# A change to a kernel

A Trainium2 kernel in raw Bass. Each change is traced through the code before it is run; then its result is given, and at the end why.

## The inputs

From the reference program:

~~~python
D_MODEL = 1024
BATCH = 1
SEQ = 1024
DEPTH = 1
SSM_WIDTH = D_MODEL // 2
SSM_GROUP = 16
SSM_GROUPS = SSM_WIDTH // SSM_GROUP
SSM_STATE = 64
N_HEADS = 8
HEAD_DIM = 64
ATTN_WIDTH = N_HEADS * HEAD_DIM
KV_DIM = HEAD_DIM
IDX_HEADS = 4
IDX_DIM = 64
INDEX_TOPK = 256
Q_BLOCK = 128
N_BRANCH = 2
D_FF = -(-8 * D_MODEL // (3 * 256)) * 256
RMS_EPS = 1e-6
DT_MIN = 1e-3
DT_MAX = 1e-1
IN_SIZES = (SSM_WIDTH, ATTN_WIDTH, KV_DIM, KV_DIM, IDX_HEADS * IDX_DIM, IDX_DIM, IDX_HEADS, N_BRANCH * D_MODEL)
IN_COLS = sum(IN_SIZES)
IN_SPLITS = tuple(int(s) for s in np.cumsum(IN_SIZES)[:-1])
DEPTH_2 = 2
SSD_HEAD_DIM = 64
SSD_WIDTH = D_MODEL
SSD_HEADS = SSD_WIDTH // SSD_HEAD_DIM
SSD_GROUPS = 4
SSD_STATE = 128
SSD_CONV = 4
SSD_CHUNK = 128
SSD_CONV_CH = SSD_WIDTH + 2 * SSD_GROUPS * SSD_STATE
DA_QK_DIM = 64
DA_V_DIM = 128
DA_HEADS = D_MODEL // DA_V_DIM
DA_QK_WIDTH = DA_HEADS * 2 * DA_QK_DIM
DA_WIDTH = DA_HEADS * DA_V_DIM
REL_BUCKETS = 32
REL_MAX_DIST = 128
def setup_inputs(seed=0):
    out = dict(first_inputs(seed))
    for name, value in second_inputs(seed + 1).items():
        if name != "x":
            out[name + "_2"] = value
    return out
def setup_inputs(seed=0):
    import zlib
    import numpy as np
    out = dict(_drawn_inputs(seed))
    spreads = {}
    factors = {'norm1_g': 3.127,
     'A_re': 8.0,
     'B_re': 3.105,
     'B_im': 3.172,
     'C_re': 3.15,
     'C_im': 3.205,
     'b_glu': 8.0,
     'q_norm_g': 8.0,
     'k_norm_g': 8.0,
     'idx_k_norm_g': 6.019}
    for name, (base, spread) in spreads.items():
        noise = np.random.default_rng([zlib.crc32(name.encode()), seed]).standard_normal(out[name].shape)
        drawn = base * np.exp(spread * noise) if base else spread * noise
        out[name] = __import__('jax').numpy.asarray(drawn.astype(out[name].dtype))
    for name, factor in factors.items():
        out[name] = (out[name] * factor).astype(out[name].dtype)
    return out
~~~

## The kernel

This version passes the check below. Parts that the changes do not touch are left out, as marked.

~~~python
from contextlib import ExitStack
import numpy as np
import concourse.bass as bass
from concourse import mybir
from concourse.alu_op_type import AluOpType as ALU
F32 = mybir.dt.float32
F32R = mybir.dt.float32r
U32 = mybir.dt.uint32
ACT = mybir.ActivationFunctionType
AX = mybir.AxisListType
P = 128
L = 1024
D = 1024
TT = L // P
KD = D // P
NC = 512
EPS = 1e-6
DMA = 16
HUGE = 1e30
class Place:
    left = []
    def __init__(self, nc, tag):
        self.nc, self.tag, self.ctx, self.signals, self.numbers = nc, tag, ExitStack(), ExitStack(), []
        self.cleared = []
# ... lines 25 to 43 left out
        for first, end in runs:
            eng.sem_clear(range(first, end))
        self.cleared, Place.left = self.cleared + Place.left, []
    def sb(self, name, shape, dt=F32, side="left"):
        return self.ctx.enter_context(self.nc.sbuf_tensor(f"{self.tag}_{name}", shape, dt, side=side))
    def ps(self, name, shape, dt=F32):
        return self.ctx.enter_context(self.nc.psum_tensor(f"{self.tag}_{name}", shape, dt))
    def sem(self, name):
        sem = self.signals.enter_context(self.nc.semaphore(f"{self.tag}_{name}"))
        self.numbers.append(sem.num)
        return sem
# ... lines 55 to 57 left out
    def __init__(self, eng, sem):
        self.eng, self.sem, self.base, self.n = eng, sem, 0, 0
# ... lines 60 to 69 left out
        self.base, self.n = self.start + r * per, 0
    def end(self, turns):
        assert self.n == self.per, (self.n, self.per)
        self.base, self.n = self.start + turns * self.per, 0
# ... lines 74 to 94 left out
        zero = pl.sem("zeroed")
# ... lines 96 to 105 left out
    def __init__(self, pl, cols, loads, raw=None):
        self.raw = pl.sb("first_raw", [P, KD, cols]) if raw is None else raw
        self.ws = pl.sb("first_ws", [P, 2, KD, cols], F32R)
        self.loads, self.cols = loads, cols
        assert sum(src.shape[1] for src in loads) == cols
    def load(self, eng, sem):
        at = 0
# ... lines 113 to 117 left out
    def __init__(self, nc, tag, AT, W, n=2, room=None, shared=None):
        self.n, self.AT, self.W = n, AT, W
        self.spare_sa, self.spare_sw = [], []
        self.place = pl = Place(nc, tag).__enter__()
        if room is None:
            self.a = pl.sb("a", [P, 2, NC], side="right") if shared is None else shared.a
            self.w = pl.sb("w", [P, 2, D], side="right") if shared is None else shared.w
            self.sa = [pl.sb(f"sa{i}", [P, 2, NC], F32R, side="right") for i in range(n)]
            self.sw = [pl.sb(f"sw{i}", [P, 2, D], F32R, side="right") for i in range(n)]
        else:
            rounded, self.w, self.a = room
            flat = rounded[:, :, :, :].rearrange("p a k l -> p (a k l)")
            self.sa = [flat[:, 6 * i * NC:(6 * i + 2) * NC].rearrange("p (a n) -> p a n", a=2) for i in range(n)]
            self.sw = [flat[:, (6 * i + 2) * NC:(6 * i + 6) * NC].rearrange("p (a n) -> p a n", a=2) for i in range(n)]
        self.loaded = [pl.sem(f"item_loaded{i}") for i in range(n)]
        self.rounded = pl.sem("item_rounded")
        self.split = pl.sem("item_split")
# ... lines 135 to 152 left out
    def __init__(self, AT, W, place, raw_a, raw_w, flat):
        self.n, self.AT, self.W = len(raw_a), AT, W
        self.ahead, self.early = [], 0
        self.place, self.flat = place, flat
        self.a, self.w = raw_a, raw_w
        n = self.n
        self.sa = [flat[:, i * D:(i + 1) * D].rearrange("p (a n) -> p a n", a=2) for i in range(n)]
        self.sw = [flat[:, (n + i) * D:(n + i + 1) * D].rearrange("p (a n) -> p a n", a=2) for i in range(n)]
        self.loaded = [place.sem(f"item_loaded{i}") for i in range(n)]
        self.rounded = place.sem("item_rounded")
        self.split = place.sem("item_split")
# ... lines 164 to 200 left out
KH = KD // 2
# ... lines 202 to 213 left out
    def __init__(self, pl, begun, following, loads, chunks):
        self.B = {n: pl.sb(f"X_{n}", [P, 2, KH, NC], F32R) for n in ("B22", "T1", "T2")}
        self.rest = pl.sb("X_B21_rest", [P, KH, NC], F32R)
        self.following = following
        self.more_sa = [pl.sb(f"sa{i}", [P, 2, NC], F32R) for i in range(1, 3)]
        self.more_sw = [pl.sb(f"sw{i}", [P, 2, D], F32R) for i in range(1, 3)]
        self.sa, self.sw = begun.sa + self.more_sa, begun.sw + self.more_sw
        self.raw = pl.sb("raw", [P, KD, 2 * P])
        self.sums = pl.sb("sums", [P, len(SUMS), KH, P])
        self.slots = [pl.sb(f"ws{i}", [P, 2, KH, P], F32R) for i in range(self.RING - 1)]
        self.slots.insert(2, self.more_sa[1][:, :, :].rearrange("p a (k n) -> p a k n", k=KH))
        self.y = pl.sb("y", [P, TT, D])
        self.second = begun.w[:, :, :].rearrange("p a n -> p (a n)").rearrange("p (k n) -> p k n", k=KD)
        self.third = self.y[:, 0:2, :].rearrange("p a n -> p (a n)").rearrange("p (k n) -> p k n", k=KD)
        self.w_ld = [pl.sem(f"chunk_loaded{s}") for s in range(2)]
        self.loads, self.order = loads, product_order(chunks)
# ... lines 230 to 264 left out
        gc = pl.sb("gc", [P, KD])
        pT = pl.ps("pT", [P, KD, NC])
# ... lines 267 to 358 left out
S_J = S_GROUPS // 2
# ... lines 360 to 362 left out
S_E, S_CP = 2 * S_J * S_C, 2 * S_J * (S_T + 1) * S_CH
class StateSpace:
    def __init__(self, pl, late, src):
        self.src = src
        self.BC = pl.sb("s_BC", [P, 4, S_J, S_CH])
        self.Bn, self.Cn = self.BC[:, 0:2, :, :], self.BC[:, 2:4, :, :]
        self.cB = late.sb("s_cB", [P, 2, S_J, S_CH], side="right")
        self.wide = late.sb("s_wide", [P, S_CP], side="right")
        self.Wn = late.sb("s_Wn", [P, 2, S_J, S_T, S_CH], side="right")
        self.E = self.wide[:, 0:S_E].rearrange("p (a j c) -> p a j c", a=2, c=S_C)
        self.CP = self.wide[:, :].rearrange("p (a j k q) -> p a j k q", a=2, j=S_J, q=S_CH)
        self.half = S_J * S_C // 2
        self.t = pl.sb("s_t", [P, 2, self.half + S_J * S_CH])
        self.small = pl.sb("s_small", [P, 28, S_J])
        names = ["ar", "ai", "ldt", "dt", "x", "y", "k", "r", "h", "sn", "cs", "em1", "mag", "tmp", "tmp2",
                 "den", "nr", "cr", "ci", "v", "e", "m8", "ur", "ui", "vr", "vi", "n2"]
        self.at = {n: self.small[:, i, :] for i, n in enumerate(names)}
        self.PW = pl.sb("s_PW", [P, 2, S_T + 1, S_J])
        self.loaded = pl.sem("s_parameters_loaded")
        self.loads = 2
# ... lines 383 to 402 left out
    def __init__(self, place, gains):
        self.gains, self.place = gains, place
        self.raw = place.sb("first_raw", [P, KD, NC], side="right")
        self.stage = place.sb("stage", [P, 4, NC], side="right")
        self.gain = place.sb("gc", [P, 8], side="right")
        flat = self.raw[:, :, :].rearrange("p k n -> p (k n)")
        self.rows = [flat[:, t * self.WIDTH:(t + 1) * self.WIDTH] for t in range(self.EARLY)]
        self.ones = place.sem("gains_set")
        self.g_ld = place.sem("gains_loaded")
        self.ld = [place.sem(f"rows_loaded{t}") for t in range(TT)]
        self.out_st = [place.sem(f"projection_stored{b}") for b in range(4)]
        self.cp_st = place.sem("outputs_stored")
# ... lines 415 to 430 left out
def first_projection(nc, tag, XT, segments, pre, ss, kept, head, p1):
    G, B = 8, 4
    chunks = []
    for seg in segments:
        width = min(NC, seg[0].shape[1])
# ... lines 436 to 438 left out
    at, PW, cB, CP, Wn, E = ss.at, ss.PW, ss.cB, ss.CP, ss.Wn, ss.E
# ... lines 440 to 445 left out
        acc = pl.ps("acc", [P, B, NC])
# ... lines 447 to 636 left out
def reduce_blocks(nc, tag, AT, W, TW, res, out, g, begun, spare, long, short, turns=None, XT=None, pre=None, after=(), sums_stored=(), room=None, banks=None):
# ... lines 638 to 660 left out
    with Place(nc, tag) as pl:
# ... lines 662 to 668 left out
            gc = pl.sb("gc", [P, KD])
# ... lines 670 to 680 left out
        acc = pl.ps("acc", [P, 2, HT, NC]) if banks is None else banks[:, :, :].rearrange("p (b t) n -> p b t n", b=2)
# ... lines 682 to 979 left out
def reduce_tokens_seven(nc, tag, AT, W, res, out, g, begun, turns, X7, W_next, merged):
# ... lines 981 to 985 left out
    with Place(nc, tag) as pl:
# ... lines 987 to 991 left out
        acc = pl.ps("acc", [P, HT, 2, NC])
        pT = acc[:, :, :, :].rearrange("p t h n -> p (t h) n")
# ... lines 994 to 1008 left out
        gc = pl.sb("gc", [P, KD])
# ... lines 1010 to 1221 left out
def swiglu_up(nc, tag, X7, Wg, Wu, hT, begun, outputs):
    chunks = Wg.shape[1] // P
    order = X7.order
    at = {key: i for i, key in enumerate(order)}
# ... lines 1226 to 1230 left out
    with Place(nc, tag) as pl:
        ws, w_ld, feature = X7.slots, X7.w_ld, X7.feature
        p1, u2, u3, gate0 = (pl.sb(n, [P, NC]) for n in ("p1", "u2", "u3", "gate0"))
        up1, gate1 = (X7.y[:, 2, q * NC:(q + 1) * NC] for q in range(2))
        blocks = [(W, TW, k) for W, TW in outputs for k in range(W.shape[0] // P // 2)]
        room = [X7.y[:, 3 + 2 * s:5 + 2 * s, :].rearrange("p a n -> p (a n)").rearrange("p (a n) -> p a n", a=4) for s in range(2)]
# ... lines 1237 to 1239 left out
        acc = pl.ps("acc", [P, 2, 3, NC])
# ... lines 1241 to 1497 left out
def merge_branches(nc, tag, ysT, yaT, Ws, Wa, gT, mT, begun, first_raw, ahead, heads_stored):
    KS = 4
    G = 2 * KD
    with Place(nc, tag) as pl:
# ... lines 1502 to 1507 left out
        acc = pl.ps("acc", [P, 4, 2, NC])
# ... lines 1509 to 1512 left out
        first = pl.sem("first_branch_summed")
# ... lines 1514 to 1518 left out
        with nc.Block(no_gpsimd_drain=True) as block:
            @block.sync
            def _(sp):
                for i, (t, _, b, k) in enumerate(src):
                    if i < len(ahead):
                        continue
                    if i == 2 * KS:
                        for stored, value in heads_stored:
                            sp.wait_ge(stored, value)
# ... lines 1528 to 1561 left out
            def _(dve):
                for i, (_, t, b, k) in enumerate(src):
                    dve.wait_ge(rounded, i + 1)
                    if i == 0:
                        for stored, value in heads_stored:
                            dve.wait_ge(stored, value)
                    dve.tensor_tensor(t[:, b, 1, k], raw[:, i % 2, k], t[:, b, 0, k].bitcast(F32), ALU.subtract).then_inc(split, 1)
                for i in range(G):
# ... lines 1570 to 1574 left out
                    dve.tensor_tensor(part[:, s, :, :], acc[:, i % 4, :, :], g[:, s, :, :], ALU.mult).then_inc(gated, 1)
# ... lines 1576 to 1598 left out
A_H, A_D = 8, 64
I_H = 4
TOPK = 256
Q0, K0, V0, QI0, KI0, WI0 = 512, 1024, 1088, 1152, 1408, 1472
GONE = -3e38
# ... lines 1604 to 1610 stand in the diff
    with Place(nc, tag) as pl:
        late_rows = pl.sb("row", [P, TT - head.EARLY, head.WIDTH])
        head.rows += [late_rows[:, i, :] for i in range(TT - head.EARLY)]
        xs = pl.sb("xs", [P, 2, 8, P])
        sq = pl.sb("sq", [P, 2, NH, A_D])
        st = pl.sb("st", [P, 2, 4, NH])
        stage = pl.sb("stage", [P, B, NC])
        pT = pl.ps("pT", [P, 2, 8, P])
        acc = pl.ps("acc", [P, B, NC])
        row, ld, gc = head.rows, head.ld, head.gain
# ... lines 1621 to 1624 left out
        copied = pl.sem("raw_columns_copied")
        kept_v = pl.sem("values_copied")
        inv = pl.sem("inverse_ready")
        scaled = pl.sem("rows_scaled")
# ... lines 1629 to 1634 stand in the diff
        out_st = [pl.sem(f"scan_stored{b}") for b in range(B)]
        with nc.Block(no_gpsimd_drain=True) as block:
            @block.sync
            def _(sp):
                def store(i):
                    n, b = i // 2, i % B
                    sp.wait_ge(moved, i + 1)
                    if i % 2 == 0:
                        sp.dma_start(kept["WT"][:, n * NC:(n + 1) * NC], stage[:, b, :]).then_inc(out_st[b], DMA)
                    else:
                        g = 8 * (n // 2) + n % 2
                        sp.dma_start(kept["K"][:, g:g + 7:2, :], stage[0:S_CH, b, :].rearrange("p (g m) -> p g m", m=P)).then_inc(out_st[b], DMA)
                for t in range(head.EARLY, TT):
# ... lines 1648 to 1650 left out
                head.wait_stores(sp, 3 * TT)
# ... lines 1652 to 1654 left out
            def _(pool):
                pl.clear_left(pool)
                pool.memset(V[:, :, A_D:2 * A_D], 1.0).then_inc(ones, 1)
                pool.wait_ge(ones, 1)
                for t in range(TT):
                    s = t % 2
                    pool.wait_ge(ld[t], DMA)
                    if t >= 2:
                        pool.wait_ge(turned, t - 1)
                    pool.tensor_copy(xs[:, s, 5:7, :], row[t][:, QI0 - Q0:KI0 - Q0].rearrange("p (a b) -> p a b", b=P)).then_inc(copied, 1)
# ... lines 1665 to 1670 stand in the diff
                def squares(t):
                    s = t % 2
                    act.wait_ge(ld[t], DMA)
                    if t >= 2:
                        act.wait_ge(mean, t - 1)
                    for q0, n, c in ((0, A_H, 0), (A_H, 1, K0 - Q0), (A_H + 1, 1, KI0 - Q0)):
                        v = row[t][:, c:c + n * A_D].rearrange("p (h d) -> p h d", d=A_D)
# ... lines 1678 to 1682 left out
                def move(i):
# ... lines 1684 to 1687 left out
                    if i % 2 == 0:
                        act.activation(stage[:, b, :], acc[:, b, :], ACT.Copy).then_inc(moved, 1)
                    else:
                        act.activation(stage[0:S_CH, b, :], acc[0:S_CH, b, :], ACT.Copy).then_inc(moved, 1)
                def features(t):
                    act.wait_ge(turned, t + 1)
                    if t == 0:
                        act.wait_ge(head.g_ld, 12 * DMA)
# ... lines 1696 to 1711 left out
            def _(dve):
                link = Link(dve, chain)
                def mean_of(t):
# ... lines 1715 to 1717 left out
                    dve.tensor_scalar(st[:, s, 1, :], st[:, s, 0, :], 1.0 / A_D, EPS, ALU.mult, ALU.add).then_inc(mean, 1)
                def scale(t):
# ... lines 1720 to 1725 left out
                    for q0, n, c, o in ((0, A_H, 0, 0), (A_H, 1, K0 - Q0, 4), (A_H, 1, K0 - Q0, 4.5),
                                        (A_H + 1, 1, KI0 - Q0, 7), (A_H + 1, 1, KI0 - Q0, 7.5)):
                        dst = xs[:, s, :, :].rearrange("p a b -> p (a b)")[:, int(o * P):int(o * P) + n * A_D]
                        last = dve.tensor_tensor(dst.rearrange("p (h d) -> p h d", d=A_D),
                                                 row[t][:, c:c + n * A_D].rearrange("p (h d) -> p h d", d=A_D),
                                                 st[:, s, 3, q0:q0 + n].unsqueeze(2).to_broadcast([P, n, A_D]), ALU.mult)
                    last.then_inc(scaled, 1)
                def features(t):
# ... lines 1734 to 1741 stand in the diff
                    scale(t)
# ... lines 1743 to 1748 stand in the diff
                    n, b = i // 2, i % B
                    if i >= B:
                        pe.wait_ge(moved, i - B + 1)
                    for q in range(4):
                        if i % 2 == 0:
                            mm = pe.transpose(acc[:, b, q * P:(q + 1) * P],
                                              ss.Wn[:, n // 4, (n % 4) * 4 + q, :, :].rearrange("p s q -> p (s q)"), ident[:, :])
                            continue
                        j, rows = 4 * (n // 2) + q, slice((n % 2) * S_N, (n % 2 + 1) * S_N)
                        for c in range(2):
                            mm = pe.matmul(acc[0:S_CH, b, q * P:(q + 1) * P], ss.cB[rows, c, j, :], ss.CP[rows, c, j, 0:S_T, :],
# ... lines 1760 to 1763 left out
                for t in range(TT):
                    pe.wait_ge(scaled, t + 1)
                    pe.wait_ge(copied, t + 1)
# ... lines 1767 to 1772 stand in the diff
                    if t + 1 < TT:
                        scan_group(2 * t + 2)
                        scan_group(2 * t + 3)
SEARCH_BITS = 31
def search_constants():
    by_act = [qb >= TT - 2 for qb in range(TOPK // P, TT)]
    width = [(qb + 1) * P for qb in range(TOPK // P, TT)]
    bits = [1 << (SEARCH_BITS - 1 - i) for i in range(SEARCH_BITS)]
    plus = [1 << 31 if a else 0 for a in by_act]
# ... lines 1782 to 1788 stand in the diff
    blocks = list(range(FIRST, TT))
    NB = len(blocks)
    ON_ACT = (NB - 2, NB - 1)
    ON_DVE = tuple(range(NB - 2))
    width = [(qb + 1) * P for qb in blocks]
    start = [sum(width[:b]) for b in range(NB)]
    ROUNDS = SEARCH_BITS + 1
    NCONST = SEARCH_BITS + 3 * NB
    Wv = Wg.rearrange("(k p) n -> p k n", p=P)
    def evicted_after(i):
        return max(0, min(chunks * G, int((4.1 * (i + 1) + 3) / 5.5)))
    with Place(nc, tag) as pl:
        rel = pl.sb("rel", [P, I_H, L])
# ... lines 1802 to 1807 left out
        acc = pl.ps("acc", [P, 2, 2, NC])
# ... lines 1809 to 1825 left out
        zeroed = pl.sem("zeroed")
        causal = pl.sem("causal_made")
# ... lines 1828 to 1841 left out
        with nc.Block(no_gpsimd_drain=True) as block:
            @block.sync
            def _(sp):
# ... lines 1845 to 1848 left out
                sp.dma_start(const[:, :], constants.partition_broadcast(P)).then_inc(c_ld, DMA)
                for c in range(chunks):
                    for g in range(G):
# ... lines 1852 to 1856 left out
                        sp.dma_start(gT[c * CW + (g // 2) * P:c * CW + (g // 2 + 1) * P, (g % 2) * NC:(g % 2 + 1) * NC],
                                     stage[:, i % B, :]).then_inc(out_st[i % B], DMA)
                        if i == 0:
                            sp.wait_ge(ready, NB * I_H)
                            for dst, src, sem in following[1:]:
                                sp.dma_start(dst, src, allow_slow_non_contiguous=True).then_inc(sem, DMA)
                        if c == chunks - 1 and g == 0:
                            sp.wait_ge(split, KD * chunks)
                            for dst, src, sem in following[:1]:
                                sp.dma_start(dst, src).then_inc(sem, DMA)
            @block.tensor
            def _(pe):
# ... lines 1869 to 1881 stand in the diff
                    pe.wait_ge(split, KD * (c + 1))
                    for g in range(G):
                        i, m, h = c * G + g, g // 2, g % 2
                        if i >= B:
                            pe.wait_ge(moved, i - B + 1)
                        split_product(pe, g_acc[:, i % B, :], lambda p, k: ws[:, s, p, k, m * P:(m + 1) * P],
                                      lambda p, k: XT[:, p, k, h * NC:(h + 1) * NC], range(KD)).then_inc(summed, 1)
            @block.scalar
            def _(act):
# ... lines 1891 to 1895 left out
                for b in range(NB):
                    for h in range(I_H):
                        act.wait_ge(ready, b * I_H + h + 1)
                        if b:
                            act.wait_ge(used, (b - 1) * I_H + h + 1)
                        act.activation(rel[:, h, 0:width[b]], acc[:, h % 2, :, :].rearrange("p a b -> p (a b)")[:, 0:width[b]],
                                       ACT.Relu).then_inc(relu, 1)
                done = 0
                for i in range(ROUNDS):
                    act.wait_ge(probed, i + 1)
                    for b in ON_ACT:
                        act.activation(junk(b), scores(b), ACT.Sign, bias=probe.bitcast(F32)[:, b:b + 1],
                                       accum_out=found[:, b:b + 1]).then_inc(counted, 1)
                    while done < evicted_after(i):
                        evict(done)
                        done += 1
# ... lines 1912 to 1918 stand in the diff
                    done += 1
                mask(0)
                evict(done)
                mask(1)
# ... lines 1923 to 1929 left out
            def _(dve):
                link = Link(dve, chain)
                link(dve.memset(word[:, :, :], 0))
                for b in range(NB):
                    for h in range(I_H):
                        dve.wait_ge(relu, b * I_H + h + 1)
# ... lines 1936 to 1938 left out
                        else:
                            dve.wait_ge(used, b * I_H + h)
# ... lines 1941 to 1944 left out
                for i in range(ROUNDS):
                    if i == 0:
                        dve.tensor_copy(probe, value).then_inc(probed, 1)
                    else:
                        dve.tensor_tensor(probe, value, bits[:, i - 1:i].to_broadcast([P, NB]), ALU.bitwise_xor).then_inc(probed, 1)
# ... lines 1950 to 1954 left out
                    dve.wait_ge(counted, (i + 1) * len(ON_ACT))
# ... lines 1956 to 1980 left out
                for j in range(NB):
                    b, tie, upto = tail(j)
# ... lines 1983 to 1990 left out
                    dve.scalar_tensor_tensor(upto, scores(b), limit[:, b:b + 1], tie, ALU.is_gt, ALU.add).then_inc(chosen, 1)
                dve.wait_ge(masked, NB)
            @block.gpsimd
            def _(pool):
                pl.clear_left(pool)
                def split_chunk(c):
# ... lines 1997 to 2003 left out
                        pool.tensor_tensor(ws[:, s, 1], w[:, s], ws[:, s, 0].bitcast(F32), ALU.subtract).then_inc(split, KD)
                        return
                    for k in range(KD):
                        if k % 2 == 0:
# ... lines 2008 to 2021 stand in the diff
                    pool.affine_select(out=d, in_=d, compare_op=ALU.is_ge, fill=UNSEEN, base=0, pattern=[[-1, P]],
# ... lines 2023 to 2028 stand in the diff
                    b, tie, _ = tail(j)
                    if j >= 2:
                        pool.wait_ge(chosen, j - 1)
                    pool.tensor_scalar(tie, scores(b), level.bitcast(F32)[:, b:b + 1], None, ALU.is_equal).then_inc(tied, 1)
    return [(out_st[b], chunks * G // B * DMA) for b in range(B)]
class ScanStart:
    def __init__(self, place, F, p1, prm, kept):
        self.room = place.sb("scan_inputs", [P, 4 * L])
        self.uc = self.room[:, :].rearrange("c (s f) -> c s f", s=S_T)
        self.skip, self.m8, self.bias = F[:, 7, 0:S_W], F[:, 7, S_W:S_W + S_J], F[:, 7, S_W + S_J:S_W + S_J + 4]
        self.uc_ld, self.m8_ld, self.skip_ld, self.bias_ld = (
            place.sem(n) for n in ("inputs_loaded", "radius_loaded", "skip_loaded", "mix_bias_loaded"))
        self.loads = [(self.uc, p1[:, 0:S_W].rearrange("(c s) f -> c s f", s=S_T), self.uc_ld),
                      (self.m8, kept["m8"], self.m8_ld),
                      (self.skip, prm["D_skip"].partition_broadcast(P), self.skip_ld),
                      (self.bias, prm["b_glu"].rearrange("(k p) -> p k", p=P), self.bias_ld)]
def attend_and_scan(nc, tag, F, V, M, ident, yT, p1, prm, kept, ysT, W_ssm, ahead, gates_stored, begun):
# ... lines 2046 to 2065 left out
    with Place(nc, tag) as pl:
        X = pl.sb("X", [P, 2, 2, L], F32R)
        K = pl.sb("K", [P, 2, L], F32R)
        S = pl.sb("S", [P, 3, L])
        E = pl.sb("E", [P, 2, L])
# ... lines 2071 to 2078 left out
        acc = pl.ps("acc", [P, 4, P])
# ... lines 2080 to 2095 left out
        CP = s_wide[:, :].rearrange("p (e a j n) -> p a e j n", e=2, a=2, n=P)
# ... lines 2097 to 2130 left out
        zeroed = pl.sem("kernels_zeroed")
# ... lines 2132 to 2148 left out
        with nc.Block(no_gpsimd_drain=True) as block:
            @block.sync
            def _(sp):
                for stored, value in gates_stored:
                    sp.wait_ge(stored, value)
                sp.dma_start(WT, kept["WT"].rearrange("p (a j n) -> p a j n", a=2, n=P)).then_inc(wt_ld, DMA)
# ... lines 2155 to 2157 left out
                sp.wait_ge(zeroed, 1)
                for s in range(S_T):
                    sp.dma_start(MTa[s * S_CH:(s + 1) * S_CH, :, s * S_CH:P],
                                 kept["K"][:, 0:S_GROUPS // 2, 0:P - s * S_CH]).then_inc(mta_ld, DMA)
# ... lines 2162 to 2170 left out
                sp.wait_ge(zeroed, 2)
# ... lines 2172 to 2190 left out
            def _(pool):
# ... lines 2192 to 2201 left out
                wr, wi, er, ei = w[:, 0, j, :], w[:, 1, j, :], decay[:, 0, 1], decay[:, 1, 1]
# ... lines 2203 to 2243 left out
                for n in range(ITEMS + 2):
# ... lines 2245 to 2248 left out
                    if n == ZERO_AT:
                        pool.wait_ge(scanned, 1)
                        pool.memset(z[:, :, 0:HALF], 0.0).then_inc(zeroed, 1)
                        pool.wait_ge(zeroed, 2)
# ... lines 2253 to 2375 left out
            def _(dve):
                link = Link(dve, scan)
                def mask(n):
                    qb, a = n % N // 2, n % 2
                    wide = (qb + 1) * P
                    dve.wait_ge(dots, n + 1)
# ... lines 2382 to 2388 stand in the diff
                    dve.wait_ge(o_out, q + 1)
                    if q >= BY_LOGS:
                        dve.reciprocal(part[:, q % 2, :], part[:, q % 2, :]).then_inc(inv, 1)
# ... lines 2392 to 2394 left out
                def scan_states():
# ... lines 2396 to 2398 left out
                    j = slice(0, S_J // 2)
                    wr, wi, er, ei = w[:, 0, j, :], w[:, 1, j, :], decay[:, 0, 0], decay[:, 1, 0]
# ... lines 2401 to 2421 left out
                    for q in range(2):
                        zf = z[:, q, HALF:2 * HALF]
                        dve.tensor_tensor_scan(zf, F[:, 4, :], zf, 0.0, ALU.mult, ALU.add).then_inc(scans_run, 1)
# ... lines 2425 to 2478 left out
                def lower_half(half):
                    cols = slice(half * NC, (half + 1) * NC)
                    dve.wait_ge(k_hi, half + 1)
                    dve.tensor_tensor(K[:, 1, cols], F[:, 4, cols], K[:, 0, cols].bitcast(F32), ALU.subtract).then_inc(k_split, 1)
                    dve.wait_ge(x_hi, half + 1)
                    for a in range(2):
                        dve.tensor_tensor(X[A_D:P, 0, a, cols], F[a * A_D:(a + 1) * A_D, 0, cols],
                                          X[a * A_D:(a + 1) * A_D, 0, a, cols].bitcast(F32), ALU.subtract).then_inc(x_split, 1)
                def lower_queries(h):
                    dve.wait_ge(x_hi, h + 2)
                    for a in range(2):
                        dve.tensor_tensor(X[A_D:P, h % 2, a, :], F[a * A_D:(a + 1) * A_D, h, :],
                                          X[a * A_D:(a + 1) * A_D, h % 2, a, :].bitcast(F32), ALU.subtract).then_inc(x_split, 1)
# ... lines 2492 to 2522 left out
            def _(act):
# ... lines 2524 to 2534 left out
                def exps(n):
                    qb, a = n % N // 2, n % 2
                    wide = (qb + 1) * P
# ... lines 2538 to 2614 left out
BUCKETS, MAX_DIST = 32, 128
# ... lines 2616 to 2623 left out
def even_inputs(nc, tag, XT, pre, rest, Wx, Wqk, qkT, Wdt, cw, cb, ident, bcT, xbt, rel_bias, one_hot, skew, far, lam, lam_src, mixer):
    G, B = 8, 4
    chunks = [(W, dst, func, i * NC) for W, dst, func in rest for i in range(W.shape[1] // NC)]
    NA = len(chunks) * G
# ... lines 2628 to 2635 left out
    at = {key: i for i, key in enumerate(order)}
    R = 5
    FEATURES = X2 // P
    with Place(nc, tag) as pl:
# ... lines 2640 to 2656 left out
        wide = t[0:BUCKETS + 1, 1, :, :]
# ... lines 2658 to 2668 left out
        blocks = {"B11": XT[:, :, 0:KH, 0:NC], "B21": XT[:, :, KH:KD, 0:NC], "B12": XT[:, :, 0:KH, NC:L], "B22": XT[:, :, KH:KD, NC:L],
                  "T1": pre.ws[:, :, 0:KH, :], "T2": pre.ws[:, :, KH:KD, :], "T3": ws[1][:, :, 0:KH, :], "T4": ws[1][:, :, KH:KD, :]}
        p1, u2, u3 = (stage[:, q, :] for q in range(3))
# ... lines 2672 to 2675 left out
        rows = bank[:, 6:8, :]
        pT = bank[:, 6:8, :].rearrange("p b (k n) -> p (b k) n", n=P)
# ... lines 2678 to 2690 left out
        kept = pl.sem("tokens_moved")
# ... lines 2692 to 3172 left out
    stored = {"rows": [(out_st[b], NA // B * DMA) for b in range(B)],
# ... lines 3174 to 3176 left out
class MixerStart:
    def __init__(self, nc, tag, dt_bias, A_log, D_skip, early, xbt, bcT):
        self.early, self.xbt, self.bcT = early, xbt, bcT
        self.first_b_c = early[:, 0:2 * G2 * P].rearrange("p (g l) -> p g l", g=2 * G2)
        self.first_inputs = early[:, 2 * G2 * P:2 * G2 * P + XB2]
        self.place = pl = Place(nc, tag).__enter__()
        self.parameters = ((0, dt_bias), (1, A_log), (3, D_skip))
        self.tri, self.ones = (pl.sb(n, [P, P], side="right") for n in ("tri", "ones"))
        self.hidden, self.unit = (pl.sb(n, [P, P], F32R, side="right") for n in ("hidden", "unit"))
        self.pr = pl.sb("pr", [P, 6, TT, H2], side="right")
        self.v = pl.sb("v", [P, 3, TT, H2], side="right")
        self.hd = pl.sb("hd", [P, 4, H2], side="right")
        self.loaded = pl.sem("parameters_loaded")
        self.bc_ld = pl.sem("first_b_c_loaded")
        self.x_ld = pl.sem("first_inputs_loaded")
        self.masks = pl.sem("masks_made")
        self.chain = pl.sem("dve")
        self.argument = pl.sem("argument_ready")
        self.exps = pl.sem("exponentials_ready")
        self.steps = pl.sem("decays_ready")
        self.sums = pl.sem("sums_ready")
        self.flat = [self.pr[:, k, :, :].rearrange("p c h -> p (c h)") for k in range(6)]
        self.work = [self.v[:, k, :, :].rearrange("p c h -> p (c h)") for k in range(3)]
# ... lines 3200 to 3205 left out
    def make_masks(self, pool, ident):
# ... lines 3207 to 3211 left out
        for t, fill in ((self.tri[:, :], 0.0), (neg, -HUGE)):
            pool.affine_select(out=t, in_=t, compare_op=ALU.is_ge, fill=fill, base=0,
                               pattern=[[1, P]], channel_multiplier=-1).then_inc(self.masks, 1)
# ... lines 3215 to 3261 left out
class AttentionStart:
    def __init__(self, nc, tag, qkT, vg, skew):
        self.qkT, self.vg, self.skew = qkT, vg, skew
        self.place = pl = Place(nc, tag).__enter__()
        self.near = pl.sb("near", [P, D_H, NEAR], side="right")
        self.X = pl.sb("X", [P, 2, 6, L], F32R, side="right")
        self.VG = [pl.sb("VG0", [P, 2, TT, D_V], side="right")]
        self.near_ld = pl.sem("near_loaded")
        self.x_ld = [pl.store_sem(f"parts_loaded{s}") for s in range(2)]
        self.v_ld = [pl.sem(f"values_loaded{s}") for s in range(2)]
        self.g_ld = [pl.sem(f"gates_loaded{s}") for s in range(2)]
# ... lines 3273 to 3314 left out
        wide = pl.sb("wide", [P, X2])
# ... lines 3316 to 3319 left out
        pT = pl.ps("pT", [P, 4, P])
# ... lines 3321 to 3608 left out
def diff_attend(nc, tag, start, far, lam, subln, ident, flip, yT, begun, banks, features_stored):
    N = 2 * TT
    WEIGHT_STEP = 3
    with Place(nc, tag) as pl:
# ... lines 3613 to 3617 left out
        S = pl.sb("S", [P, 2, 2, L])
        E = pl.sb("E", [P, 2, 2, L])
        W = pl.sb("W", [P, 2, L])
# ... lines 3621 to 3647 left out
        kept = pl.sem("output_kept")
# ... lines 3649 to 3658 left out
        zeroed = pl.sem("flip_zeroed")
        flipped = pl.sem("flip_made")
        def heads(eng, body):
            for h in range(D_H):
                body(h, h % 2, h // 2, h == 0, h == D_H - 1)
        with nc.Block(no_gpsimd_drain=True) as block:
# ... lines 3665 to 3680 left out
            def _(pool):
# ... lines 3682 to 3692 left out
                pool.affine_select(out=flip[:, :], in_=flip[:, :], compare_op=ALU.not_equal, fill=1.0,
                                   base=1 - P, pattern=[[1, P]], channel_multiplier=1).then_inc(flipped, 1)
# ... lines 3695 to 3918 left out
R_H, R_D = 16, 128
# ... lines 3920 to 3934 left out
def odd_recurrence(nc, tag, XT, W, lower, masks, norm_w, ident, yT, pre, begun, KE, banks):
    C = TT
# ... lines 3937 to 3965 left out
    with Place(nc, tag) as pl:
# ... lines 3967 to 3973 left out
        F = pl.sb("F", [P, 3, L])
        V = pl.sb("V", [P, 2, C, R_D])
        G = pl.sb("G", [P, 2, C, R_D])
# ... lines 3977 to 3980 left out
        AT = pl.sb("AT", [P, 2, C, P])
# ... lines 3982 to 3987 left out
        acc, pA, pO = banks[:, 0:2, :], banks[:, 2:4, :], banks[:, 5:7, :]
# ... lines 3989 to 3992 left out
        zeroed = pl.sem("zeroed")
# ... lines 3994 to 4009 left out
        at = pl.sem("weights_taken")
# ... lines 4011 to 4042 left out
        with nc.Block(no_gpsimd_drain=True) as block:
# ... lines 4044 to 4248 left out
            def _(act):
# ... lines 4250 to 4280 left out
                def step(n, j):
# ... lines 4282 to 4304 left out
                    if Pn and j == 4:
# ... lines 4306 to 4310 left out
                        act.activation(F[:, h % 3, :], F[:, h % 3, :], ACT.Sigmoid).then_inc(sg, 1)
# ... lines 4312 to 4314 left out
                    if Pn and j == 5:
# ... lines 4316 to 4319 left out
                        act.activation(BB[:, sb, :], F[:, (n + 1) % 3, :], ACT.Ln).then_inc(lf, 1)
# ... lines 4321 to 4339 left out
            def _(pool):
# ... lines 4341 to 4350 left out
                def begin():
                    pool.memset(AT[:], 0.0).then_inc(zeroed, 1)
                    pool.memset(ones[:, :], 1.0).then_inc(zeroed, 1)
# ... lines 4354 to 4396 left out
def build_program(nc, a, out):
    def scratch(name, *shape):
        return nc.dram_tensor(name, shape, F32, kind="Internal").ap()
    p1 = scratch("first_projection", L, WI0 + I_H)
    kept = {"E": scratch("scan_decays", P, S_E), "m8": scratch("scan_radius", P, S_J), "CP": scratch("scan_out", P, S_CP),
            "WT": scratch("scan_in", P, 2 * S_J * P), "K": scratch("scan_kernels", S_CH, S_GROUPS, P)}
    gT = scratch("gates", 2 * D, L)
# ... lines 4404 to 4407 left out
    qkT = tuple(nc.dram_tensor(n, (2 * D, L), F32R, kind="Internal").ap() for n in ("q_k_hi", "q_k_lo"))
# ... lines 4409 to 4411 left out
    TW = [scratch(f"weight_sums_{n}", a[n].shape[1] // 2, 4 * NC) for n in ("w_ffn_down", "even_w_out_2", "odd_w_out_2")]
    Place.left = []
    with ExitStack() as ctx:
        ident = ctx.enter_context(nc.sbuf_tensor("ident", [P, P], F32))
# ... lines 4416 to 4418 left out
        with ExitStack() as first:
            XT = first.enter_context(nc.sbuf_tensor("l0_XT", [P, 2, KD, L], F32R, side="right"))
            late = Place(nc, "l0s").__enter__()
            head = HeadRows(late, (a["q_norm_g"][0], a["k_norm_g"][0], a["idx_k_norm_g"][0]))
            with Place(nc, "l0w") as pw:
                pre = FirstChunk(pw, NC, [w[:, NC:2 * NC]], head.raw)
                ss = StateSpace(pw, late, a["s_parameters"])
                input_norm(nc, "l0_norm", a["x"][0], a["norm1_g"][0], XT, ident, pre, ss, head.stage)
                first_projection(nc, "in", XT, ((w[:, NC:2 * NC], p1[:, NC:2 * NC], False, ACT.Copy),
                                                (w[:, 2 * NC:WI0 + I_H], p1[:, 2 * NC:WI0 + I_H], False, ACT.Copy),
                                                (w[:, 0:NC], p1[:, 0:NC], False, ACT.Copy)), pre,
                                 ss, kept, head, p1)
            merge_place = Place(nc, "merge_first").__enter__()
            F = merge_place.sb("F", [P, 8, L])
# ... lines 4433 to 4443 stand in the diff
                heads_stored = attend_and_scan(nc, "aa", F, V, M, ident, yaT, p1, s5, kept, ysT, a["w_proj_ssm"][0], ahead,
                                               gates_stored, scan)
        begun = FirstItems(nc, "out1_first", mT, a["w_out"][0], 1)
        merged = merge_branches(nc, "merge", ysT, yaT, a["w_proj_ssm"][0], a["w_proj_attn"][0], gT, mT, begun, F, ahead, heads_stored)
# ... lines 4448 to 4450 left out
        following = FirstTiles(hT, a["w_ffn_down"][0], down_place, tiles_of(begun.a[:, :, :].rearrange("p a n -> p (a n)")) + raw_w[3:],
                               raw_w[:3], down_place.sb("split", [P, 6 * D], F32R, side="right"))
        with Place(nc, "ffn") as pl:
            chunks = a["w_ffn_gate"].shape[2] // P
            X7 = SevenProducts(pl, begun, following, [a[n][0][:, 0:P] for n in ("w_ffn_gate", "w_ffn_up")], chunks)
# ... lines 4456 to 4458 left out
            stored, sums_stored = swiglu_up(nc, "up", X7, a["w_ffn_gate"][0], a["w_ffn_up"][0], hT, begun,
# ... lines 4460 to 4466 left out
        first_loads = early.sb("first", [P, 2 * G2 * P + XB2])
        with Place(nc, "l1_room") as pl:
            room = tiles_of(pl.sb("tiles", [P, 56 * NC]))
        with Place(nc, "l1") as pl:
            XT = pl.sb("XT", [P, 2, KD, L], F32R)
# ... lines 4472 to 4492 left out
        with Place(nc, "l2_room") as pl:
            room = tiles_of(pl.sb("tiles", [P, 44 * NC]))
        begun.look_ahead(out2_place, zip(room[0:5], room[5:10]))
        banks = ctx.enter_context(nc.psum_tensor("banks", [P, 8, NC], F32))
        stored = diff_attend(nc, "da", attention, far, lam, a["subln_w_2"][0], ident, flip, yT[X2:X2 + D, :], begun, banks,
# ... lines 4498 to 4500 left out
        with Place(nc, "l2") as pl:
            XT = pl.sb("XT", [P, 2, KD, L], F32R)
# ... lines 4503 to 4513 left out
            stored = odd_recurrence(nc, "hg", XT, o, a["hgrn_lower_bounds_2"], a["level_masks"], a["hgrn_norm_w_2"][0], ident,
# ... lines 4515 to 4527 left out
    rows = [arrays.pop(n).reshape(S_J, P).T for n in ("A_re", "A_im")]
# ... lines 4529 to 4543 left out
~~~

## The check

Each version is built for the chip and then run in the instruction-level simulator with its race detector on. The run must end, and the outputs must be finite and agree with the reference within bounds. A version can fail by a data race, a semaphore race, a deadlock, NaN or inf, wrong values, a read of memory that it has not written, or a refusal by the build. The simulator fills memory that was never written with NaN and refuses most reads of bytes that still belong to an earlier tile.

## Change 1, to the kernel above

~~~diff
--- before.py
+++ after.py
@@ -1604,7 +1604,22 @@
 UNSEEN = -1e37
 def mask_at(qb):
     return P * (qb * (qb + 1) // 2)
-def sparse_prepare(nc, tag, p1, head, F, V, wi, ident, ss, kept):
+MASK_CUT = 5
+def mask_of(M, qb, n, skip=0):
+    first = mask_at(qb) + skip
+    return M[0][:, first:first + n] if qb < MASK_CUT else M[1][:, first - mask_at(MASK_CUT):first - mask_at(MASK_CUT) + n]
+class FullHeads:
+    FIRST = TOPK // P
+    def __init__(self, F, room):
+        n = L - self.FIRST * P
+        self.even = F[:, 5:7, self.FIRST * P:L]
+        self.odd = room[:, 0:2 * n].rearrange("p (a t) -> p a t", a=2)
+    def block(self, h, qb):
+        return (self.even, self.odd)[h % 2][:, h // 2, (qb - self.FIRST) * P:(qb - self.FIRST + 1) * P]
+    def write_rows(self, odd, qb):
+        rows = slice(A_D, P) if odd else slice(0, A_D)
+        return (self.even, self.odd)[odd][rows, :, (qb - self.FIRST) * P:(qb - self.FIRST + 1) * P]
+def sparse_prepare(nc, tag, p1, head, F, V, wi, heads, ident, ss, kept):
     NH = A_H + 2
     B = 4
     ON_ACT = 4
@@ -1629,6 +1644,8 @@
         turned = pl.sem("rows_transposed")
         stored = pl.sem("features_stored")
         stored_act = pl.sem("first_features_stored")
+        stored_q = pl.sem("index_heads_stored")
+        cleared = pl.sem("other_rows_zeroed")
         chain = pl.sem("dve")
         made = pl.sem("scan_group_made")
         moved = pl.sem("scan_group_moved")
@@ -1665,6 +1682,12 @@
                     pool.tensor_copy(V[:, t:t + 1, 0:A_D], row[t][:, V0 - Q0:QI0 - Q0].unsqueeze(1))
                     pool.tensor_scalar(wi[:, t, :], row[t][:, WI0 - Q0:WI0 - Q0 + I_H], I_H ** -0.5 * A_D ** -0.5, None,
                                        ALU.mult).then_inc(kept_v, 1)
+                    if t == 1:
+                        pool.wait_ge(kept_v, 2)
+                        pool.memset(heads.even[A_D:P, :, :], 0.0).then_inc(cleared, 1)
+                        pool.wait_ge(cleared, 1)
+                        pool.memset(heads.odd[0:A_D, :, :], 0.0).then_inc(cleared, 1)
+                        pool.wait_ge(cleared, 2)
                 pool.wait_ge(kept_v, TT)
             @block.scalar
             def _(act):
@@ -1734,8 +1757,12 @@
                     dve.wait_ge(turned, t + 1)
                     if t == 0:
                         dve.wait_ge(head.g_ld, 12 * DMA)
-                    dve.tensor_tensor(F[:, ON_ACT:8, t * P:(t + 1) * P], pT[:, t % 2, ON_ACT:8, :],
-                                      gc[:, ON_ACT:8].unsqueeze(2).to_broadcast([P, 8 - ON_ACT, P]), ALU.mult).then_inc(stored, 1)
+                    if t >= heads.FIRST:
+                        for odd in range(2):
+                            rows = slice(odd * A_D, (odd + 1) * A_D)
+                            dve.tensor_copy(heads.write_rows(odd, t), pT[rows, t % 2, 5:7, :]).then_inc(stored_q, 1)
+                    dve.tensor_tensor(F[:, ON_ACT:8:3, t * P:(t + 1) * P], pT[:, t % 2, ON_ACT:8:3, :],
+                                      gc[:, ON_ACT:8:3].unsqueeze(2).to_broadcast([P, 2, P]), ALU.mult).then_inc(stored, 1)
                 mean_of(0)
                 mean_of(1)
                 for t in range(TT):
@@ -1743,6 +1770,7 @@
                     if t + 2 < TT:
                         mean_of(t + 2)
                     features(t)
+                dve.wait_ge(stored_q, 2 * (TT - heads.FIRST))
             @block.tensor
             def _(pe):
                 def scan_group(i):
@@ -1767,6 +1795,8 @@
                     if t >= 2:
                         pe.wait_ge(stored, t - 1)
                         pe.wait_ge(stored_act, t - 1)
+                    if t - 2 >= heads.FIRST:
+                        pe.wait_ge(stored_q, 2 * (t - 1 - heads.FIRST))
                     for k in range(8):
                         last = pe.transpose(pT[:, t % 2, k, :], xs[:, t % 2, k, :], ident[:, :])
                     last.then_inc(turned, 1)
@@ -1782,7 +1812,7 @@
     minus = [p ^ 0xFFFFFFFF for p in plus]
     least = np.array([2 * TOPK - w if a else TOPK for a, w in zip(by_act, width)], np.float32).view(np.uint32)
     return np.array(bits + plus + minus + [int(x) for x in least], np.uint32)
-def masks_and_gates(nc, tag, F, wi, M, XT, Wg, gT, constants, w, following):
+def masks_and_gates(nc, tag, F, wi, heads, M, XT, Wg, gT, constants, w, following):
     FIRST = TOPK // P
     CW, G, B = 2 * P, 4, 4
     chunks = Wg.shape[1] // CW
@@ -1869,13 +1899,12 @@
                 for b in range(NB):
                     qb = blocks[b]
                     for h in range(I_H):
-                        rows, s, i = slice((h % 2) * A_D, (h % 2 + 1) * A_D), h % 2, b * I_H + h
+                        s, i = h % 2, b * I_H + h
                         if i >= 2:
                             pe.wait_ge(relu, i - 1)
                         for c in range(0, (qb + 1) * P, NC):
                             n = min(NC, (qb + 1) * P - c)
-                            mm = pe.matmul(acc[:, s, c // NC, 0:n], F[rows, 5 + h // 2, qb * P:(qb + 1) * P],
-                                           F[rows, 7, c:c + n], start=True, stop=True)
+                            mm = pe.matmul(acc[:, s, c // NC, 0:n], heads.block(h, qb), F[:, 7, c:c + n], start=True, stop=True)
                         mm.then_inc(ready, 1)
                 for c in range(chunks):
                     s = c % 2
@@ -1912,7 +1941,7 @@
                 def mask(j):
                     b, _, upto = tail(j)
                     act.wait_ge(chosen, j + 1)
-                    act.activation(M[:, mask_at(blocks[b]):mask_at(blocks[b]) + width[b]], upto, ACT.Copy,
+                    act.activation(mask_of(M, blocks[b], width[b]), upto, ACT.Copy,
                                    scale=HUGE, bias=-HUGE).then_inc(masked, 1)
                 while done < chunks * G - 3:
                     evict(done)
@@ -2008,14 +2037,7 @@
                             pool.wait_ge(probed, (KD // 2) * (c - 1) + k // 2 + 1)
                         pool.tensor_tensor(ws[:, s, 1, k, :], w[:, s, k, :], ws[:, s, 0, k, :].bitcast(F32),
                                            ALU.subtract).then_inc(split, 1)
-                n = mask_at(FIRST)
                 split_chunk(0)
-                pool.memset(M[:, 0:n], 0.0).then_inc(zeroed, 1)
-                pool.wait_ge(zeroed, 1)
-                for qb in range(FIRST):
-                    m = M[:, mask_at(qb) + qb * P:mask_at(qb) + (qb + 1) * P]
-                    pool.affine_select(out=m, in_=m, compare_op=ALU.is_ge, fill=-HUGE, base=0, pattern=[[-1, P]],
-                                       channel_multiplier=1).then_inc(causal, 1)
                 for b in range(NB):
                     pool.wait_ge(used, (b + 1) * I_H)
                     d = scores(b)[:, blocks[b] * P:]
@@ -2023,6 +2045,12 @@
                                        channel_multiplier=1).then_inc(hid, 1)
                 for c in range(1, chunks):
                     split_chunk(c)
+                pool.memset(mask_of(M, 0, mask_at(FIRST)), 0.0).then_inc(zeroed, 1)
+                pool.wait_ge(zeroed, 1)
+                for qb in range(FIRST):
+                    m = mask_of(M, qb, P, skip=qb * P)
+                    pool.affine_select(out=m, in_=m, compare_op=ALU.is_ge, fill=-HUGE, base=0, pattern=[[-1, P]],
+                                       channel_multiplier=1).then_inc(causal, 1)
                 pool.wait_ge(causal, FIRST)
                 pool.wait_ge(ranked, 1)
                 for j in range(1, NB):
@@ -2382,7 +2410,7 @@
                     if n >= 3:
                         dve.wait_ge(expd, n - 2)
                     dve.tensor_tensor_reduce(S[:, n % 3, 0:wide], pS[:, a, :, :].rearrange("p a b -> p (a b)")[:, 0:wide],
-                                             M[:, mask_at(qb):mask_at(qb) + wide], -A_D ** -0.5, -GONE, ALU.add, ALU.min,
+                                             mask_of(M, qb, wide), -A_D ** -0.5, -GONE, ALU.add, ALU.min,
                                              least[:, n % 4, :]).then_inc(masked, 1)
                 def finish(q):
                     qb = q % TT
@@ -4433,11 +4461,13 @@
             with Place(nc, "att") as pa:
                 V = pa.sb("V", [P, TT, 2 * A_D])
                 wi = pa.sb("wi", [P, TT, I_H])
-                sparse_prepare(nc, "ap", p1, head, F, V, wi, ident, ss, kept)
+                M = [pa.sb("M", [P, mask_at(MASK_CUT)])]
+                heads = FullHeads(F, M[0])
+                sparse_prepare(nc, "ap", p1, head, F, V, wi, heads, ident, ss, kept)
                 late.close()
-                M = pa.sb("M", [P, mask_at(TT)])
+                M.append(pa.sb("M_late", [P, mask_at(TT) - mask_at(MASK_CUT)]))
                 scan = ScanStart(pa, F, p1, s5, kept)
-                gates_stored = masks_and_gates(nc, "am", F, wi, M, XT, w[:, WI0 + I_H:], gT, a["search_constants"],
+                gates_stored = masks_and_gates(nc, "am", F, wi, heads, M, XT, w[:, WI0 + I_H:], gT, a["search_constants"],
                                                scan.room[:, :].rearrange("p (s k n) -> p s k n", s=2, k=KD), scan.loads)
                 first.close()
                 ahead = [merge_place.sem(f"raw_loaded{i}") for i in range(7)]
~~~

### Trace

1. Hunks in order.
   - `mask_of` splits the mask into `M[0]` (qb < 5) and `M[1]`. `FullHeads` gives `even` in F[:, 5:7, 256:1024] and `odd` in `M[0]`.
   - `sparse_prepare` takes `heads` and adds the semaphores `stored_q` and `cleared`.
   - Pool zeroes the other halves at t == 1.
   - DVE `features` copies blocks 5 and 6 raw and multiplies blocks 4 and 7. A final wait on `stored_q` is added.
   - PE gains a `stored_q` wait before it reuses `pT`.
   - The score matmul goes from 64 rows to 128.
   - ACT mask writes use `mask_of`.
   - The memset and affine_select of the first masks move after the split chunks.
   - The attention mask read uses `mask_of`.
   - `M[0]` is allocated before `sparse_prepare` and `M_late` after `late.close()`.

2. Sizes and indices.
   - mask_at(5) = 128·15 = 1920 floats. `odd` needs 2·768 = 1536, so it fits.
   - qb = 4 begins at 1280 and is 640 wide, ending exactly at 1920. qb = 5 begins at 0 in `M[1]`.
   - qb = 7 begins at 3584−1920 = 1664 and ends at 2688. `M_late` is 4608−1920 = 2688.
   - The first-mask memset covers mask_at(2) = 384 columns. The diagonals are at 0 and at 128+128 = 256, each 128 wide.
   - All are in range, and no mask straddles the cut.

3. Are the gains lost on blocks 5 and 6? The old line multiplied 4..7 by `gc`; the new copy does not. `g_ld` counts 12 DMAs. Three gain vectors of 64 go to both halves of four query columns (8), of column 4 (2) and of column 7 (2), which makes 12. Columns 5 and 6 would then hold the value behind `gains_set`, whose write is not printed; the semaphore's name and the attribute `ones` indicate 1.0. Index queries have no norm gain in the inputs, which list only `idx_k_norm_g`. The raw copy is therefore the same value. `ON_ACT:8:3` with ON_ACT = 4 picks 4 and 7, which is two blocks and matches `[P, 2, P]`.

4. Are all 128 rows of both operands written?
   - Head 0 reads even[:, 0]. Rows 0..63 come from the copy with odd = 0 and rows 64..127 from the Pool memset.
   - Head 1 reads odd[:, 0]. Rows 64..127 come from pT rows 64..127, where transposed block 5 holds head 1, and rows 0..63 from the second memset.
   - Heads 2 and 3 use index 1, block 6.
   - The key operand F[:, 7] has both halves, because `scale` writes KI at o = 7 and at 7.5, and the features multiply covers all partitions.
   - Zero times a finite key adds nothing to the dot product. Columns (qb−2)·128 agree between `write_rows` and `block`.
   - F[:, 5:7, 0:256] is now unwritten, but score blocks start at FIRST = 2. No printed line reads those columns of 5 or 6 beforehand.

5. Does the Pool memset overlap the DVE writes? They touch complementary partition halves: 64..127 against 0..63 in `even`, and the reverse in `odd`. The bytes are disjoint and need no order. Pool waits `kept_v` 2 after two increments (t = 0, 1), then `cleared` 1, then 2. All are met by its own earlier instructions. The waits finish before the block ends, which matters because the block skips the Pool drain. No other engine waits on `cleared`.

6. `pT` reuse.
   - At t = 2 and 3 the new wait does not apply, and buffers 0 and 1 had no head copies.
   - At t = 4, t−2 = 2, the wait is for 2·(4−1−2) = 2, both copies of t = 2. At t = 7 it is for 8, the copies of t = 2..5.
   - DVE makes those copies after `turned`, which comes from transposes already issued, so there is no cycle.
   - The final total is 2·6 = 12 and equals 2·(TT−2).
   - Could banks clash? Each `pT` buffer is 4 KiB, two banks. ACT takes blocks 0..3 and DVE 4..7, so they are in different banks. The copies keep to that second bank.
   - Each copy has one PSUM input and an fp32 SBUF output, starting at the same partition (0 or 64), which is legal for VectorE.

7. Score matmul. Both operands start at partition 0 with K = 128, the stationary operand is 128 columns and the moving one at most 512, so one bank. `acc` indexing and the `ready`, `relu` and `used` counts are unchanged. Dropping the variable `rows` leaves no reader in the printed hunk.

8. Is `M[0]` overwritten while PE still reads `odd`? That is the danger of sharing. The old early memset would have erased it, and it has moved. Pool now passes `used` ≥ (b+1)·I_H for every b, ending at NB·I_H = 24, before the memset. Each `used` follows DVE's `relu` wait, ACT's `ready` wait, and PE's completion increment on the matmul. So the last read of `odd` precedes the memset. ACT writes columns from 384 on only after `chosen`, which DVE issues after all scores and rounds. The chain covers that too.

9. Does the moved Pool block break waits? `zeroed` is awaited by Pool right after its increment, then two affine_selects raise `causal` to 2, and `pool.wait_ge(causal, FIRST)` follows. The printed waits on `zeroed` and `causal` are Pool's. `split_chunk(c)` for c ≥ 1 waits on `probed`, which needs no causal mask. Any reader of those semaphores in omitted lines is not visible.

10. In `attend_and_scan`, `mask_of(M, qb, wide)` with qb = 0..7 gives the same columns as before, now split. ACT and Pool wrote them in an earlier block. Other uses of `M` as a tensor, if any, would be in omitted lines.

11. Space in `sparse_prepare`, bytes per partition.
    - Right: XT 65536, raw 16384, stage 8192, gc 32, cB 2048, wide 18432, Wn 16384, which sums to 127008.
    - Left: ident 512, F 32768, V 4096, wi 128, M 7680, late rows 4·3856 = 15424, xs 8192, sq 5120, st 320, stage 8192, which sums to 82432.
    - The total is 209440 against about 208 KiB, so about 3,400 are left. Row count 4 assumes EARLY = 4, the most that 4096 floats hold at width 964. Lines 4416 to 4418 could add a small tile; one of 512 bytes would still fit.
    - In the next phase `M[0]` and `M_late` sum to the old 18432, so nothing grows.

12. Could `M[0]`'s earlier position hold bytes a pending DMA still reads? Its place was previously the start of `late_rows`, written at once by loads. The projection and CP stores named in `head` draw on right-side `late` tiles, which do not move. The Place order stays stacked: the inner place closes before `M_late`, and `late` is on the right.

13. Weighing. No fault was met. The riskiest new access is PE's read of `odd` inside `M[0]`, closed by `pool.wait_ge(used, (b + 1) * I_H)` before the moved memset. The remaining doubt is the about 3.3 KiB of space and unseen uses of `M`. The forecast is that the version will pass.

Verdict before the run: it passes the check (chance of passing: 86 in 100).

### Result

The version passed the check.

## Why change 1 passed

A near version failed with a data race:

~~~text
RaceCondition: Serialization hazard (Pool instruction with Q7 core 4 writing SBUF partitions 64-79 then Pool instruction with Q7 core 0 writing SBUF partitions 64-79): the earlier instruction is Pool instruction #68 and engine Pool is only synchronized with Pool instructions through #62 when the current instruction issues; two Q7 cores both reading, or both writing, the same 16 SBUF partitions at the same time can corrupt data and hang the Pool engine (seen on trn2 hardware). Make the Pool engine wait for the earlier instruction's completion before it issues the current one.
Earlier instruction:
[cut]
~~~

From that version to this one:

~~~diff
--- before.py
+++ after.py
@@ -1684,7 +1684,9 @@
                                        ALU.mult).then_inc(kept_v, 1)
                     if t == 1:
+                        pool.wait_ge(kept_v, 2)
                         pool.memset(heads.even[A_D:P, :, :], 0.0).then_inc(cleared, 1)
+                        pool.wait_ge(cleared, 1)
                         pool.memset(heads.odd[0:A_D, :, :], 0.0).then_inc(cleared, 1)
-                pool.wait_ge(cleared, 2)
+                        pool.wait_ge(cleared, 2)
                 pool.wait_ge(kept_v, TT)
             @block.scalar
~~~

The riskiest spot is Pool's two half-partition memsets at `t == 1`. In a Pool compute instruction the Q7 cores are counted from the operand's start partition. The row copies and the `wi` `tensor_scalar` start at partition 0, so core 4 serves partitions 64-79. `heads.even[A_D:P, :, :]` starts at 64, so there core 0 serves them.

The GPSIMD page says consecutive Pool instructions are no barrier between cores. The message adds that two cores both writing the same 16 partitions at the same time are a hazard; it names partitions and sets no condition on the bytes.

In the message's pair, core 4 then core 0 on 64-79, the later instruction is the `even` memset, the only new Pool instruction here that starts at 64. The entry for the earlier one is cut; by its place in the code it is the `wi` `tensor_scalar` or a neighbouring copy before the memset. `pool.wait_ge(kept_v, 2)` orders it: `kept_v` reaches 2 when the `t == 1` `tensor_scalar` completes.

Going the other way, the next trip's start-0 instructions put core 4 back on 64-79. The `cleared` waits now finish inside the `if`; the near version waited for `cleared` 2 only after the loop. No run isolates this second pair, nor either `cleared` wait alone.

The shared `M[0]` also holds. Its memset follows `pool.wait_ge(used, (b + 1) * I_H)` up to 24, after PE's last read of `odd`.

On a chip. No chip run of this version is shown, and a pass in the simulator leaves that open.

The trace in hindsight. The forecast was right. Step 8 closed the largest data hazard, the reuse of `M[0]`, soundly. The step numbers recount correctly, but step 13 ranked PE's read of `odd` as the riskiest access and left the Pool pair out of its remaining doubts. Step 5 missed the decisive rule: it compared Pool with DVE, checked that the waits can be met, and gave their use as finishing before the block ends. It never compared the memset starting at 64 with its start-0 Pool neighbours. Step 3 guessed the value behind `gains_set`; step 11 rested on constants and allocations partly left out; step 12 assumed allocation positions; steps 9 and 10 left unseen readers open. The pass settles the build's space doubt and shows no failure in this check from the unseen uses.

To carry over. When a Pool instruction with a nonzero start partition is added among Pool instructions starting at 0, map each operand's partitions to Q7 cores from its own start. Check for a completion wait on both sides, even when the bytes are disjoint.
